# A change to a kernel

A Trainium2 kernel in raw Bass. Each change is traced through the code before it is run; then its result is given, and at the end why.

## The inputs

From the reference program:

~~~python
D_MODEL = 1024
BATCH = 1
SEQ = 256
DEPTH = 1
GRID_W = 64
CTX_LEN = 256
HEAD_DIM = 64
ROPE_THETA = 10000.0
NORM_EPS = 1e-6
Q_BLOCK = 128
DIFF_HEADS = 4
DIFF_V_DIM = 2 * HEAD_DIM
DIFF_WIDTH = DIFF_HEADS * DIFF_V_DIM
GQA_Q_HEADS = 8
GQA_KV_HEADS = 2
GQA_GROUP = GQA_Q_HEADS // GQA_KV_HEADS
GQA_WIDTH = GQA_Q_HEADS * HEAD_DIM
MIX_WIDTH = DIFF_WIDTH + GQA_WIDTH
GQA_KV_WIDTH = GQA_KV_HEADS * HEAD_DIM
IN_COLS = 3 * DIFF_WIDTH + GQA_WIDTH + 2 * GQA_KV_WIDTH
_IN_SPLITS = (DIFF_WIDTH, 2 * DIFF_WIDTH, 3 * DIFF_WIDTH,
              3 * DIFF_WIDTH + GQA_WIDTH, 3 * DIFF_WIDTH + GQA_WIDTH + GQA_KV_WIDTH)
PEER_HEADS = 8
PEER_N_KEYS = 128
PEER_N_EXPERTS = PEER_N_KEYS * PEER_N_KEYS
PEER_QUERY_DIM = 256
PEER_HALF = PEER_QUERY_DIM // 2
PEER_TOPK = 16
PEER_CHUNK = 128
CONV_WIDTH = 512
CONV_K = 31
HGRN_HEADS = 4
HGRN_DK = 128
HGRN_DV = 128
HGRN_KW = HGRN_HEADS * HGRN_DK
HGRN_VW = HGRN_HEADS * HGRN_DV
CHUNK = 64
MEM_LEN = 256
XA_HEADS = 4
TOP_K = 2
def setup_inputs(seed=0):
    out = dict(first_inputs(seed))
    for name, value in second_inputs(seed + 1).items():
        if name != "x":
            out[name + "_2"] = value
    return out
def setup_inputs(seed=0):
    import zlib
    import numpy as np
    out = dict(_drawn_inputs(seed))
    spreads = {}
    factors = {'norm1_g': 5.014,
     'norm2_g': 5.535,
     'diff_lq1': 8.0,
     'diff_subln_g': 2.946,
     'gqa_q_norm_g': 8.0,
     'gqa_k_norm_g': 8.0,
     'norm_mix_g_2': 3.256,
     'conv_ln_g_2': 25.837,
     'conv_ln_b_2': 28.834,
     'hgrn_onorm_g_2': 7.222,
     'norm_xa_g_2': 8.0,
     'norm_mem_g_2': 4.026,
     'router_group_b_2': 64.0,
     'router_expert_b_2': 29.304,
     'final_norm_g_2': 7.861,
     'diff_lq2': 2.9,
     'conv_b_2': 8.0,
     'norm_ffn_g_2': 8.0,
     'router_group_w_2': 2.99,
     'router_expert_w_2': 2.887,
     'moe_w_gate_2': 2.777}
    for name, (base, spread) in spreads.items():
        noise = np.random.default_rng([zlib.crc32(name.encode()), seed]).standard_normal(out[name].shape)
        drawn = base * np.exp(spread * noise) if base else spread * noise
        out[name] = jnp.asarray(drawn.astype(out[name].dtype))
    for name, factor in factors.items():
        out[name] = (out[name] * factor).astype(out[name].dtype)
    return out
~~~

## The kernel

This version passes the check below. Parts that the changes do not touch are left out, as marked.

~~~python
import math
from contextlib import ExitStack
import numpy as np
import concourse.bass as bass
from concourse import mybir
F32 = mybir.dt.float32
F32R = mybir.dt.float32r
U32 = mybir.dt.uint32
I32 = mybir.dt.int32
ALU = mybir.AluOpType
ACT = mybir.ActivationFunctionType
AX = mybir.AxisListType.X
P = 128
D = 1024
KT = D // P
T = 256
TT = T // P
# ... lines 18 to 84 left out
for _n, _w in (("ident", 128), ("iota", 128), ("ones", 128), ("before", 128), ("halves", 128), ("swap", 128),
# ... lines 86 to 98 left out
FAMILIES = {
    "vector_marks": (("cs_zeroed", 1), ("eps_ready", 1), ("ones_ready", 1), ("sq1_summed", 2), ("picks_ready", 1), ("lprod_ready", 1), ("gs1_ready", 1), ("gk_normed", 1), ("rest_taken", 1), ("mod_taken", 1), ("od_normed", 1), ("pair_ident_ready", 1), ("od1_normed", 1), ("memn_ready", 1), ("fg2_ready", 1), ("fg_mix_ready", 1), ("lbd_ready", 1), ("h3_lo_ready", 1), ("f_ready", 1), ("kk_ready", 1), ("conv_ready", 1), ("conv_centred", 1), ("conv_normed", 1), ("router_scaled", 1), ("bias5_ready", 1), ("logitT_ready", 1), ("chosen_ready", 1),),
    "scalar_marks": (("cs_ready", 1), ("mod_rows_taken", 4), ("lam_exp", 1), ("h3_hi_ready", 1), ("lb_ready", 1), ("logf_ready", 1), ("ms2_taken", 1), ("cross_ready", 1), ("exp5_ready", 1),),
    "tensor_marks": (("mod1_ready", 1), ("lam_sums", 1), ("cross_mm", 1), ("logits_mm", 1), ("logits_turned", 1), ("places_mm", 1),),
# ... lines 103 to 106 left out
    "exponentials_ready": (("exp_ready", 32), ("xexp_ready", 4)),
    "squares_ready": (("sq1_ready", 2), ("sqg_ready", 5), ("sqo_ready", 1), ("sq2_ready", 8), ("sqo1_ready", 1), ("sq2b_ready", 1), ("sqm_ready", 1), ("sqx_ready", 8), ("sqh_ready", 2), ("sqc_ready", 1), ("sqn_ready", 8), ("part5_ready", 2), ("ss5_ready", 1)),
# ... lines 109 to 115 stand in the diff
}
FAMILY, BASE = {}, {}
# ... lines 118 to 122 left out
def base(name):
    return BASE[name]
def build(nc, t):
    ctx = ExitStack()
    with ctx:
# ... lines 128 to 133 left out
        def S(name):
            name = FAMILY.get(name, name)
            if name not in sems:
                sems[name] = ctx.enter_context(nc.semaphore(name))
            return sems[name]
        def three(ap, n):
            return ap.rearrange("p (a b) -> p a b", a=n)
# ... lines 141 to 147 left out
        X = sb("X", KT * T)
        H = sb("H", KT * T)
# ... lines 150 to 152 left out
        small, work = misc[:, 0:2300], misc[:, 2300:6396]
        bank = [ctx.enter_context(nc.psum_tensor(f"bank{i}", [P, 512], F32)) for i in range(8)]
# ... lines 155 to 160 left out
        def area(start, cols):
            return big[:, start:start + cols]
        ident, ones, halves, swap = cst("ident"), cst("ones"), cst("halves"), cst("swap")
        Xv, Hv = three(X[:], KT), three(H[:], KT)
# ... lines 165 to 230 left out
        gathered = [area(18432 + 2 * UNIT * i, 2 * UNIT) for i in range(GATHERS)]
        ring_parts, big_parts = (
# ... lines 233 to 239 stand in the diff
        eps2 = small[:, 659:660]
        up = area(0, 4 * (CONV_K - 1 + T)).rearrange("p (c t) -> p c t", c=4)
# ... lines 242 to 261 left out
        first_parts = [nc.alloc_sbuf_tensor_at(f"first{i}_parts", [P, cols], F32R, offset=place_of[where] + 4 * a).ap()
# ... lines 263 to 283 left out
        xmx, xnmx, xrs, xri = (small[:, 1532 + 8 * i:1540 + 8 * i] for i in range(4))
        w_exp = [area(20480, 12288), area(8192, 12288)]
# ... lines 286 to 292 stand in the diff
        ffn_g = work[:, 0:1024]
        hg = three(area(4096, 1024), KT)
        hg_spent = area(4096, 1024)
        y_hi, y_lo = (big_parts[:, a:a + 1024] for a in (6144, 5120))
        sel, selw = three(area(7168, 256), TT), three(area(7424, 256), TT)
        selT = big_parts[:, 7680:7936]
        w_slot = small[:, 136:137]
        silu, hid = small[:, 140:652], small[:, 652:1164]
        hidT = three(small[:, 1164:1676], 4)
        fin_g = const[:, 256:1280]
        x5 = three(work[:, 2048:4096], TT)
        chosen, weight, place = (three(small[:, 1700 + 64 * i:1764 + 64 * i], TT) for i in range(3))
        r_w = three(small[:, 1892:2180], KT)
# ... lines 306 to 315 left out
        most, rnd = rr[:, 20:21], rr[:, 21:22]
        rounds = rr[:, 22:23].bitcast(I32)
        ss5, ri5 = rr[:, 24:26], rr[:, 26:28]
# ... lines 319 to 321 left out
        fin_part = rr[:, 32:36]
# ... lines 323 to 372 left out
        def _(sp):
# ... lines 374 to 421 left out
            for m in range(RING, PAIRS2):
# ... lines 423 to 431 left out
                if m == 32:
                    sp.dma_start(ffn_g, t["ffn_g"].broadcast_to([P, D])).then_inc(S("router_in"), 16)
                if m == 12:
                    sp.dma_start(r_w.rearrange("p k n -> p (k n)"), t["router_w"]).then_inc(S("router_in"), 16)
# ... lines 436 to 457 left out
            sp.wait_ge(S("h_tok_ready"), base("h_tok_ready") + 3)
# ... lines 459 to 468 left out
            sp.wait_ge(S("places_mm"), base("places_mm") + 1)
            sp.dma_start(fin_g, t["final_g"].broadcast_to([P, D])).then_inc(S("final_in"), 16)
# ... lines 471 to 478 left out
            with sp.If(n > 1):
                with sp.Fori(1, n) as r:
                    with sp.Fori(0, 3) as i:
                        for f in range(PHASES):
                            load_again(r * 16 + i * PHASES + f, i * PHASES + f, f)
# ... lines 484 to 489 stand in the diff
        def _(pool):
# ... lines 491 to 504 left out
        def _(act):
            chain = [0]
            def link(ins):
                chain[0] += 1
                ins.then_inc(S("act_own"), 1)
                act.wait_ge(S("act_own"), chain[0])
            act.wait_ge(S("c_in"), 16)
            act.wait_ge(S("cs_zeroed"), base("cs_zeroed") + 1)
            act.activation(cs32[:, :, 0:2], three(cT, KT), ACT.Silu).then_inc(S("cs_ready"), 1)
# ... lines 514 to 518 left out
            act.activation(sq[:, :, T:2 * T], Xv, ACT.Square).then_inc(S("sq1_ready"), 1)
            act.wait_ge(S("ctx_in"), 16)
            act.activation(sq[:, :, 0:T], ctxT, ACT.Square).then_inc(S("sq1_ready"), 1)
            act.wait_ge(S("ss1_ready"), base("ss1_ready") + 1)
            act.wait_ge(S("eps_ready"), base("eps_ready") + 1)
            act.activation(rs1, bank[6][:], ACT.Sqrt, scale=1.0 / D, bias=eps).then_inc(S("std1_ready"), 1)
            for n in range(4):
                first_done(act, "mod", 4 * n + 3)
                act.activation(mod_rows[:, n * 512:(n + 1) * 512], bank[n][:], ACT.Copy).then_inc(S("mod_rows_taken"), 1)
# ... lines 528 to 536 left out
            for half in range(2):
                c = slice(4 * half, 4 * half + 4)
                act.activation(hAll_hi[:, c, :], hAll[:, c, :], ACT.Copy).then_inc(S("hAll_hi_ready"), 1)
            def lead_in(m):
# ... lines 541 to 545 left out
                act.activation(high_of(m), split_unit(m), ACT.Copy).then_inc(S("in_hi_ready"), 1)
# ... lines 547 to 550 left out
            for n, (what, i) in enumerate(W_IN_UNITS):
# ... lines 552 to 555 left out
                if what == "gq":
                    act.activation(sq[:, 2 + i // 2, (i % 2) * T:(i % 2 + 1) * T], src, ACT.Square).then_inc(S("sqg_ready"), 1)
                    act.activation(dst[what](i), src, ACT.Copy, scale=v("gq_g")).then_inc(S("win_taken"), 1)
                else:
                    act.activation(dst[what](i), src, ACT.Copy).then_inc(S("win_taken"), 1)
                for m in LEAD_AT.get(n, ()):
                    lead_in(m)
                if (what, i) == ("gk", 0):
                    act.wait_ge(S("win_taken"), n + 1)
                    act.activation(sq[:, 0, :], gkT, ACT.Square).then_inc(S("sqg_ready"), 1)
# ... lines 566 to 573 left out
                if n == 13:
                    act.wait_ge(S("rest_summed"), 1)
                    act.activation(rest_rows, bank[7][:], ACT.Copy).then_inc(S("rest_rows_taken"), 1)
# ... lines 577 to 580 left out
            def exps(i):
                slot = P_slot(i)
                for r in range(2):
# ... lines 584 to 587 left out
                    act.activation(Pb[:, slot, r, :], bank[score_bank(i, r)][:], ACT.Exp, scale=score_scale(i, r),
                                   bias=nmx[:, c:c + 1], accum_out=rsum[:, c:c + 1]).then_inc(S("exp_ready"), 1)
# ... lines 590 to 650 left out
            def gate_exp(s):
                act.wait_ge(S("best_ready"), s + 1)
                act.activation(gate[:, s % 2, :], best[:, s % 2, :], ACT.Exp, bias=gmax[:, s % 2:s % 2 + 1],
                               accum_out=gsum[:, s % 2:s % 2 + 1]).then_inc(S("gate_exp"), 1)
# ... lines 655 to 802 left out
            for lev in range(LEVELS + 2):
# ... lines 804 to 806 left out
                if lev == 0:
# ... lines 808 to 810 left out
                    act.activation(rs2n[:, P:T], bank[6][:, 0:P], ACT.Copy).then_inc(S("ms2_taken"), 1)
# ... lines 812 to 818 left out
            act.activation(cross, three(bank[7][:], 4), ACT.Copy).then_inc(S("cross_ready"), 1)
            for n in range(2):
# ... lines 821 to 823 left out
                act.activation(sqh[:, 2 * n:2 * n + 2, :].rearrange("p h t -> p (h t)"), bank[6 + n][:], ACT.Square).then_inc(S("sqh_ready"), 1)
            act.wait_ge(S("conv_centred"), base("conv_centred") + 1)
            act.activation(sqc, cv, ACT.Square).then_inc(S("sqc_ready"), 1)
            take2([("gr", 4)])
            act.wait_ge(S("varc_ready"), base("varc_ready") + 1)
            act.activation(rstdc, bank[5][:, 0:T], ACT.Sqrt, scale=1.0 / CC, bias=eps).then_inc(S("stdc_ready"), 1)
            for n in range(2):
                act.wait_ge(S("ssh_ready"), base("ssh_ready") + n + 1)
                act.activation(rsh[:, n * 512:(n + 1) * 512], bank[6 + n][:], ACT.Sqrt, scale=1.0 / P, bias=eps).then_inc(S("stdh_ready"), 1)
            act.wait_ge(S("ms2_taken"), base("ms2_taken") + 1)
            act.activation(rs2n, rs2n, ACT.Sqrt, scale=1.0 / D, bias=eps).then_inc(S("std2n_ready"), 1)
            take2([("gr", 5)])
            act.wait_ge(S("conv_normed"), base("conv_normed") + 1)
            for i in range(4):
                act.activation(cv[:, i, :], cv[:, i, :], ACT.Silu, scale=v("conv_ln_g", i), bias=v("conv_ln_b", i)).then_inc(S("conv_act"), 1)
            act.wait_ge(S("conv_act"), 4)
            act.activation(cv_hi, cv, ACT.Copy).then_inc(S("cv_hi_ready"), 1)
            take2([("gr", i) for i in (6, 7)])
            for n in range(2):
                act.wait_ge(S("och_normed"), 2 * n + 2)
                act.activation(och_hi[:, 2 * n:2 * n + 2, :], och[:, 2 * n:2 * n + 2, :], ACT.Copy).then_inc(S("och_hi_ready"), 1)
# ... lines 845 to 847 left out
            for i in range(4):
                lead2(22 + i)
                act.wait_ge(S("merged"), i + 1)
                act.activation(mix_hi[:, 2 * i:2 * i + 2, :], gcs[:, 2 * i:2 * i + 2, :], ACT.Copy).then_inc(S("mix_hi_ready"), 1)
            for k in range(KT):
                if k < KT - 1:
                    lead2(26 + k)
                act.wait_ge(S("x3_ready"), base("x3_ready") + k + 1)
                act.activation(sqn[:, k, :], Xv[:, k, :], ACT.Square).then_inc(S("sqn_ready"), 1)
                act.activation(h_hi[:, k, :], Xv[:, k, :], ACT.Copy, scale=v("norm_xa_g", k)).then_inc(S("h4_hi_ready"), 1)
# ... lines 858 to 860 left out
            act.activation(rsn, bank[6][:, 0:T], ACT.Sqrt, scale=1.0 / D, bias=eps).then_inc(S("stdn_ready"), 1)
# ... lines 862 to 868 left out
            def take_xPT(h):
                act.wait_ge(S("xPT_mm"), h + 1)
                act.activation(xPT[:, h, :, :].rearrange("p k q -> p (k q)"), bank[6 + h % 2][:], ACT.Copy).then_inc(S("xPT_ready"), 1)
# ... lines 872 to 875 left out
            def take_values(h):
                act.wait_ge(S("xpv_ready"), base("xpv_ready") + h + 1)
                act.activation(h_hi[:, 2 * h:2 * h + 2, :], three(second_bank("xq", 4 + h)[:], 2), ACT.Copy).then_inc(S("xo_hi_ready"), 1)
# ... lines 879 to 894 left out
                lead2(m)
            def take_turned(half, sums):
# ... lines 897 to 909 stand in the diff
            for tt in range(TT):
# ... lines 911 to 917 stand in the diff
            act.wait_ge(S("rounds_ready"), 1)
# ... lines 919 to 935 stand in the diff
                    silu_of(r * 16 + i)
                    take_gathered(r * 16 + i + 1)
                    take_y(r * 16 + i)
                silu_of(r * 16 + 15)
# ... lines 940 to 958 stand in the diff
            at = [0]
# ... lines 960 to 1624 left out
                    pe.wait_ge(S("xo_lo_ready"), base("xo_lo_ready") + i + 1)
                project_split([("xo", i)], h_hi, h_lo, ("xo_hi_ready", base("xo_hi_ready") + 4), ("xo_lo_ready", base("xo_lo_ready") + 4))
# ... lines 1627 to 1641 stand in the diff
            for i in range(1, 7):
                outputs(i)
                turn_tokens(i - 1)
            for k in range(6):
                route(k)
            outputs(7)
# ... lines 1648 to 1681 stand in the diff
            gather(0)
            pe.wait_ge(S("rounds_ready"), 1)
            n = pe.value_load(rounds[0:1, :], min_val=1, max_val=4)
            def both(out, slots, weights, k, n):
                for a in range(2):
                    c = slice(a * CAP, (a + 1) * CAP)
                    last = nc.tensor.matmul(out[c, :], slots[:, c], weights[a], start=(k == 0), stop=(k == n - 1))
                return last
# ... lines 1690 to 1694 left out
            def gate_up(q, r, m, f):
                pe.wait_ge(S("hg_ready"), q + 1)
                for g in range(4):
# ... lines 1698 to 1722 stand in the diff
                for g in range(4, 6):
                    places = [three(x, 2) for x in landed(r, m, f, g)]
                    for b in range(2):
                        if g == 4 and not last_pair:
# ... lines 1727 to 1733 stand in the diff
                gate_up(q, r, m, f)
                scatter(q - 1)
# ... lines 1736 to 1738 left out
            with pe.Fori(0, n) as r:
# ... lines 1740 to 1749 left out
                pe.wait_ge(S("selT_ready"), q0 + 15)
# ... lines 1751 to 1754 left out
                pe.wait_ge(S("selT_ready"), q0 + 16)
                for b in range(2):
# ... lines 1757 to 1765 stand in the diff
        @block.vector
        def _(dve):
            chain = [0]
            def link(ins):
                chain[0] += 1
                ins.then_inc(S("dve_own"), 1)
                dve.wait_ge(S("dve_own"), chain[0])
# ... lines 1773 to 1776 left out
            for side in (1, 0):
                dve.wait_ge(S("sq1_ready"), base("sq1_ready") + 2 - side)
                a = slice(side * T, (side + 1) * T)
                dve.reduce_sum(sq_sum[:, a], sq[:, :, a].rearrange("p k t -> p t k"), AX).then_inc(S("sq1_summed"), 1)
            dve.wait_ge(S("const_in"), 16)
            dve.reduce_sum(group_sum, ident.rearrange("p (j m) -> p m j", j=4)[:, 0:2, :], AX)
            dve.tensor_copy(group_pick, ident.rearrange("p (j m) -> p m j", j=4)[:, 0, :]).then_inc(S("picks_ready"), 1)
# ... lines 1784 to 1786 left out
            link(dve.reciprocal(rs1, rs1))
# ... lines 1788 to 1791 left out
            link(dve.tensor_tensor(hAll[:, :, T:2 * T], Xv, wide(rs1[:, T:2 * T], KT), ALU.mult))
            dve.wait_ge(S("mod1_ready"), base("mod1_ready") + 1)
            link(dve.tensor_tensor(mod3[:, 0:16, :], three(bank[7][:, 0:32], 16), each(v("b_mod", 0, 16), 2), ALU.add))
# ... lines 1795 to 1799 left out
            for k in range(KT):
                dve.tensor_scalar(hAll[:, k, T:2 * T], hAll[:, k, T:2 * T], gs_x[:, k:k + 1], mod3[:, k, 0:1],
                                  ALU.mult, ALU.add).then_inc(S("h_x_ready"), 1)
# ... lines 1803 to 1822 left out
            def rope(x, n):
# ... lines 1824 to 1831 left out
                dve.tensor_tensor(x, rt[:, 0, 0:n, :], rt[:, 1, 0:n, :], ALU.add).then_inc(S("rope_done"), 1)
                dve.wait_ge(S("rope_done"), i + 1)
            def rest_in(m):
                dve.wait_ge(S("in_hi_ready"), m + 1)
                dve.tensor_tensor(split_unit(m, ring_parts), split_unit(m), high_of(m), ALU.subtract).then_inc(S("in_lo_ready"), 1)
            for n in range(3):
                mod_pair()
                if n in (0, 1):
                    c = slice(4 * n, 4 * n + 4)
                    dve.wait_ge(S("hAll_hi_ready"), n + 1)
                    dve.tensor_tensor(hAll_lo[n], hAll[:, c, :], hAll_hi[:, c, :], ALU.subtract).then_inc(S("hAll_lo_ready"), 1)
# ... lines 1843 to 1983 left out
            def dot(b):
# ... lines 1985 to 1988 left out
                dve.scalar_tensor_tensor(u, u, 1.0, x_pairs[b // (BLOCKS // 2)][:, b % 2, :], ALU.mult, ALU.mult,
                                         accum_out=dots[:, b % 32:b % 32 + 1]).then_inc(S("dot_ready"), 1)
# ... lines 1991 to 2183 left out
            dve.tensor_tensor(cv, cv, wide(mean, 4), ALU.subtract).then_inc(S("conv_centred"), 1)
# ... lines 2185 to 2190 left out
            for n in range(2):
# ... lines 2192 to 2197 left out
                if n == 0:
                    dve.wait_ge(S("cv_hi_ready"), base("cv_hi_ready") + 1)
                    dve.tensor_tensor(cv_lo, cv, cv_hi, ALU.subtract).then_inc(S("cv_lo_ready"), 1)
            for n in range(2):
                dve.wait_ge(S("och_hi_ready"), base("och_hi_ready") + n + 1)
                dve.tensor_tensor(och_lo[:, 2 * n:2 * n + 2, :], och[:, 2 * n:2 * n + 2, :], och_hi[:, 2 * n:2 * n + 2, :],
                                  ALU.subtract).then_inc(S("och_lo_ready"), 1)
            dve.wait_ge(S("std2n_ready"), base("std2n_ready") + 1)
            link(dve.reciprocal(rs2n, rs2n))
            def mix_rest(i):
                dve.wait_ge(S("mix_hi_ready"), base("mix_hi_ready") + i + 1)
                dve.tensor_tensor(mix_lo[:, 2 * i:2 * i + 2, :], gcs[:, 2 * i:2 * i + 2, :], mix_hi[:, 2 * i:2 * i + 2, :],
                                  ALU.subtract).then_inc(S("mix_lo_ready"), 1)
            for i in range(4):
# ... lines 2212 to 2214 left out
                for k in (2 * i, 2 * i + 1):
                    dve.scalar_tensor_tensor(Xv[:, k, :], Xv[:, k, :], v("final_norm_g", k), rs2n, ALU.mult, ALU.mult).then_inc(S("x2n_ready"), 1)
            for i in range(4):
# ... lines 2218 to 2220 left out
                dve.tensor_tensor(gcs[:, 2 * i:2 * i + 2, :], gcs[:, 2 * i:2 * i + 2, :], grs[:, 2 * i:2 * i + 2, :], ALU.add).then_inc(S("merged"), 1)
# ... lines 2222 to 2225 left out
            dve.wait_ge(S("x2n_ready"), base("x2n_ready") + KT)
            dve.wait_ge(S("router_in"), 32)
            dve.tensor_tensor(r_w, r_w, each(v("norm_ffn_g", 0, 8), 36), ALU.mult).then_inc(S("router_scaled"), 1)
            for i in range(8):
                second_done(dve, "mix", i)
                dve.tensor_tensor(Xv[:, i, :], second_bank("mix", i)[:, 0:T], Xv[:, i, :], ALU.add).then_inc(S("x3_ready"), 1)
                dve.wait_ge(S("h4_hi_ready"), base("h4_hi_ready") + i + 1)
                dve.wait_ge(S("x3_ready"), base("x3_ready") + i + 1)
                dve.scalar_tensor_tensor(h_lo[:, i, :], Xv[:, i, :], v("norm_xa_g", i), h_hi[:, i, :], ALU.mult, ALU.subtract).then_inc(S("h4_lo_ready"), 1)
# ... lines 2235 to 2249 left out
            def x_normalise(h):
                c = slice(2 * h, 2 * h + 2)
                dve.wait_ge(S("xexp_ready"), base("xexp_ready") + h + 1)
                link(dve.reciprocal(xri[:, c], xrs[:, c]))
                dve.tensor_tensor(xP[:, h, :, :], xP[:, h, :, :], each(xri[:, c], T), ALU.mult).then_inc(S("xP_ready"), 1)
            def values_rest(h):
                dve.wait_ge(S("xo_hi_ready"), base("xo_hi_ready") + h + 1)
                dve.tensor_tensor(h_lo[:, 2 * h:2 * h + 2, :], three(second_bank("xq", 4 + h)[:], 2), h_hi[:, 2 * h:2 * h + 2, :],
                                  ALU.subtract).then_inc(S("xo_lo_ready"), 1)
# ... lines 2259 to 2274 left out
            for i in range(8):
                second_done(dve, "xo", i)
                dve.tensor_tensor(Xv[:, i, :], second_bank("xo", i)[:, 0:T], Xv[:, i, :], ALU.add).then_inc(S("x4_ready"), 1)
                if i < 6:
                    rest2(42 + i)
# ... lines 2280 to 2307 stand in the diff
                ins = dve.max(gm8[:, tt, :], g8[:, tt, :])
            link(ins)
            for tt in range(TT):
                dve.max_index(gi8[:, tt, :], gm8[:, tt, :], g8[:, tt, :])
            link(dve.tensor_tensor(gex, logit[:, :, 0:GROUPS], gm8[:, :, 0:1].broadcast_to([P, TT, GROUPS]), ALU.subtract))
# ... lines 2313 to 2318 left out
            for tt in range(TT):
                ins = dve.reduce_sum(i8[:, tt, :], prod[:, tt, :, :].rearrange("p g e -> p e g"), AX)
# ... lines 2321 to 2327 left out
            dve.tensor_tensor(e21.unsqueeze(2), em8[:, :, 1:2], em8[:, :, 0:1], ALU.subtract).then_inc(S("shifted5"), 1)
            link(dve.tensor_copy(eif, ei8[:, :, 0:2]))
            dve.scalar_tensor_tensor(eid, gif.broadcast_to([P, TT, TOP_K]), float(PER_GROUP), eif, ALU.mult, ALU.add).then_inc(S("eid_ready"), 1)
            dve.wait_ge(S("eid_ready"), 1)
            oh, ohw, picked = (three(scr[:, a:a + 64], TT) for a in (0, 72, 184))
            for tt in range(TT):
                dve.tensor_scalar(chosen[:, tt, :], cst("iota")[:, 0:EXPERTS], eid[:, tt, 0:1], None, ALU.is_equal)
                ins = dve.tensor_scalar(oh[:, tt, :], cst("iota")[:, 0:EXPERTS], eid[:, tt, 1:2], None, ALU.is_equal)
            link(ins)
            dve.tensor_tensor(chosen, chosen, oh, ALU.add).then_inc(S("chosen_ready"), 1)
            dve.tensor_scalar(cmp4, cst("iota")[:, 0:4], float(CAP), None, ALU.mult)
            dve.wait_ge(S("chosen_ready"), base("chosen_ready") + 1)
# ... lines 2340 to 2349 stand in the diff
                    for a in range(2):
                        e = slice(2 * p + a, 2 * p + a + 1) if isinstance(p, int) else bass.ds(p * 2 + a, 1)
                        ins = nc.vector.tensor_scalar(out[:, tt, a * CAP:(a + 1) * CAP], iota_cap, place[:, tt, e], scale[:, tt, e],
# ... lines 2353 to 2359 stand in the diff
            dve.wait_ge(S("exp5_ready"), base("exp5_ready") + 1)
            link(dve.reduce_sum(gsm, gex, AX))
            link(dve.scalar_tensor_tensor(den, e21, 1.0, gsm, ALU.add, ALU.mult))
            link(dve.reciprocal(w12[:, :, 0], den))
# ... lines 2364 to 2368 left out
            link(dve.tensor_tensor(weight, weight, ohw, ALU.add))
# ... lines 2370 to 2374 left out
            def middle(q, p, moved=None):
                one_hot(selw, weight, p).then_inc(S("selw_ready"), 1)
                if moved is not None:
                    dve.wait_ge(S("selw_ready"), q + 1)
                    nc.vector.tensor_scalar(place, place, -float(CAP), None, ALU.add).then_inc(S("place_moved"), 1)
                    dve.wait_ge(S("place_moved"), moved)
# ... lines 2381 to 2416 stand in the diff
        a = a.T
        return np.ascontiguousarray(a.reshape(-1, P, a.shape[1]).transpose(1, 0, 2)).reshape(P, -1)
# ... lines 2419 to 2439 left out
    for n, k in (("lam_q", "q"), ("lam_k", "k")):
        vec[n] = np.zeros((P, 2), np.float32)
# ... lines 2442 to 2447 left out
    first = {"mod": tiles(g["w_mod"][0]), "dq": w_in[0:4], "dk": w_in[4:8], "dv": w_in[8:12], "gq": tiles(gq),
# ... lines 2449 to 2454 left out
    o["first"][15:17] = tiles(g["w_in"][0][:, 1024:1536], 2 * P)
# ... lines 2456 to 2494 left out
        half = 1 << lev
# ... lines 2496 to 2514 left out
~~~

## The check

Each version is built for the chip and then run in the instruction-level simulator with its race detector on. The run must end, and the outputs must be finite and agree with the reference within bounds. A version can fail by a data race, a semaphore race, a deadlock, NaN or inf, wrong values, a read of memory that it has not written, or a refusal by the build. The simulator fills memory that was never written with NaN and refuses most reads of bytes that still belong to an earlier tile.

## Change 1, to the kernel above

~~~diff
--- before.py
+++ after.py
@@ -109,7 +109,7 @@
     "deviation_ready": (("std1_ready", 1), ("stdg_ready", 2), ("stdo_ready", 1), ("std2_ready", 1), ("stdo1_ready", 1), ("std2b_ready", 1), ("stdm_ready", 1), ("stdx_ready", 1), ("stdc_ready", 1), ("stdh_ready", 2), ("std2n_ready", 1), ("stdn_ready", 1), ("std5_ready", 2), ("part5_scaled", 2), ("std6_ready", 2)),
     "sums_ready": (("ss1_ready", 1), ("ssg_ready", 2), ("sso_ready", 1), ("ss2_ready", 1), ("sso1_ready", 1), ("ss2b_ready", 1), ("ssm_ready", 1), ("ssx_ready", 1), ("ms2_ready", 1), ("meanc_ready", 1), ("varc_ready", 1), ("ssh_ready", 2), ("ssn_ready", 1)),
     "h_ready": (("h_x_ready", 8), ("H3_ready", 8), ("xq_taken", 8), ("h_tok_ready", 3)),
-    "x_ready": (("x1_ready", 16), ("x2_ready", 8), ("x2n_ready", 8), ("x3_ready", 8), ("x4_ready", 8), ("x5_ready", 4)),
+    "x_ready": (("x1_ready", 16), ("x2_ready", 8), ("x2n_ready", 8), ("x3_ready", 8), ("x4_ready", 8), ("x5_ready", 5)),
     "high_parts_ready": (("cv_hi_ready", 1), ("och_hi_ready", 2), ("mix_hi_ready", 4), ("h4_hi_ready", 8), ("xo_hi_ready", 4)),
     "low_parts_ready": (("cv_lo_ready", 1), ("och_lo_ready", 2), ("mix_lo_ready", 4), ("h4_lo_ready", 8), ("xo_lo_ready", 4)),
     "vectors_in": (("mem_in", 16), ("masks_in", 16), ("final_in", 16)),
@@ -233,7 +233,6 @@
             nc.alloc_sbuf_tensor_at(f"{name}_parts", [P, cols], F32R, offset=place_of[name]).ap()
             for name, cols in (("ring", RING * 2 * UNIT), ("big", P * T)))
         fg2, gain2 = three(misc[:, 700:1724], KT), small[:, 668:676]
-        zeros = small[:, 136:648]
         sqx0, sqx1 = three(H[:, UNIT:2 * UNIT], KT), three(area(18432, UNIT), KT)
         rsx = area(13440, 256)
         rs2n = area(18048, 256)
@@ -286,7 +285,7 @@
         slot_at = [[w[:, 2048 * s:2048 * (s + 1)] for w in w_exp] for s in range(6)]
         slot_at += [[ring[:, 4096 * a + 2048 * s:4096 * a + 2048 * (s + 1)] for a in range(2)] for s in range(2)]
         slot_at += [[H[:], work[:, 2048:4096]], [X[:], work[:, 0:2048]]]
-        h_tok, x_tok = three(area(0, 2048), TT), three(area(2048, 2048), TT)
+        h_tok = three(area(0, 2048), TT)
         x_turned = [bank[b][:] for b in range(4, 8)]
         junk5 = three(area(4096, 2048), 4)
         logitT = area(6144, 256)
@@ -484,6 +483,7 @@
                     load_again(r * 16 + 15, 15, 0)
             for tt in range(TT):
                 sp.wait_ge(S("out_ready"), tt + 1)
+                sp.wait_ge(S("out_scaled"), tt + 1)
                 sp.dma_start(t["out"][tt * P:(tt + 1) * P, :], x5[:, tt, :]).then_inc(S("out_written"), 16)
             sp.wait_ge(S("out_written"), 16 * TT)
         @block.gpsimd
@@ -897,13 +897,7 @@
                 act.wait_ge(S("x_turned"), half + 1)
                 for tt in range(TT):
                     act.activation(junk5[:, 2 * half + tt, :], x_turned[2 * tt + half], ACT.Square, accum_out=sums[:, tt:tt + 1]).then_inc(S("ss5_tok"), 1)
-            def copy_turned(half):
-                if half == 1:
-                    act.wait_ge(S("h_tok_ready"), base("h_tok_ready") + 2)
-                for tt in range(TT):
-                    act.activation(x_tok[:, tt, half * 512:(half + 1) * 512], x_turned[2 * tt + half], ACT.Copy).then_inc(S("x_tok_ready"), 1)
             take_turned(0, first5)
-            copy_turned(0)
             act.activation(spare5[:, 0:1], eps, ACT.Sqrt)
             take_turned(1, second5)
             act.wait_ge(S("bias5_ready"), base("bias5_ready") + 1)
@@ -911,7 +905,6 @@
                 act.wait_ge(S("ss5_tok"), 3 + tt)
                 act.activation(ss5[:, tt:tt + 1], second5[:, tt:tt + 1], ACT.Sqrt, scale=1.0 / D, bias=bias5[:, tt:tt + 1]).then_inc(S("std5_ready"), 1)
             act.activation(spare5[:, 1:2], eps, ACT.Exp)
-            copy_turned(1)
             act.wait_ge(S("shifted5"), 2)
             act.activation(gex, gex, ACT.Exp)
             act.activation(e21, e21, ACT.Exp).then_inc(S("exp5_ready"), 1)
@@ -919,17 +912,17 @@
             n = act.value_load(rounds[0:1, :], min_val=1, max_val=4)
             def silu_of(q):
                 act.wait_ge(S("gate_mm"), q + 1)
-                nc.scalar.activation(silu, bank[4][:], ACT.Silu).then_inc(S("silu_ready"), 1)
+                nc.scalar.activation(silu, bank[0][:], ACT.Silu).then_inc(S("silu_ready"), 1)
             def take_gathered(q):
                 for b in range(2):
                     act.wait_ge(S(("gather_half", "gather_mm")[b]), q + 1)
-                    nc.scalar.activation(hg[:, 4 * b:4 * b + 4, :].rearrange("p k n -> p (k n)"), bank[6 + b][:], ACT.Copy).then_inc(
+                    nc.scalar.activation(hg[:, 4 * b:4 * b + 4, :].rearrange("p k n -> p (k n)"), bank[2 + b][:], ACT.Copy).then_inc(
                         S(("hg_half", "hg_ready")[b]), 1)
             def take_y(q):
                 act.wait_ge(S("down_mm"), q + 1)
                 act.wait_ge(S("selT_ready"), q + 1)
                 for b in range(2):
-                    nc.scalar.activation(y_hi[:, 512 * b:512 * (b + 1)], bank[6 + b][:], ACT.Copy, scale=w_slot).then_inc(S("y_hi_ready"), 1)
+                    nc.scalar.activation(y_hi[:, 512 * b:512 * (b + 1)], bank[2 + b][:], ACT.Copy, scale=w_slot).then_inc(S("y_hi_ready"), 1)
             with act.Fori(0, n) as r:
                 take_gathered(r * 16)
                 with act.Fori(0, EXPERTS // 2 - 1) as i:
@@ -940,19 +933,24 @@
                 take_y(r * 16 + 15)
             act.activation(fin_part[:, 2:3], eps, ACT.Sqrt)
             for tt in range(TT):
-                act.wait_ge(S("x5_ready"), base("x5_ready") + tt + 1)
-                act.activation(hg_spent[:, tt * 512:(tt + 1) * 512], x5[:, tt, 0:512], ACT.Square, accum_out=fin_part[:, tt:tt + 1]).then_inc(S("part5_ready"), 1)
+                act.wait_ge(S("round_done0"), n)
+                if tt == 1:
+                    act.wait_ge(S("x5_ready"), base("x5_ready") + 1)
+                act.activation(hg_spent[:, tt * 512:(tt + 1) * 512], bank[4 + 2 * tt][:], ACT.Square, accum_out=fin_part[:, tt:tt + 1]).then_inc(S("part5_ready"), 1)
                 act.wait_ge(S("part5_ready"), base("part5_ready") + tt + 1)
                 act.activation(fin_part[:, tt:tt + 1], fin_part[:, tt:tt + 1], ACT.Identity, scale=1.0 / D, bias=eps).then_inc(S("part5_scaled"), 1)
             for tt in range(TT):
                 if tt == 0:
                     act.wait_ge(S("ss5_first"), 1)
                 else:
-                    act.wait_ge(S("x5_ready"), base("x5_ready") + tt + 3)
-                    act.activation(hg_spent[:, tt * 512:(tt + 1) * 512], x5[:, tt, 512:1024], ACT.Square, accum_out=ss5[:, tt:tt + 1]).then_inc(S("ss5_ready"), 1)
+                    act.wait_ge(S("round_done1"), n)
+                    act.activation(hg_spent[:, tt * 512:(tt + 1) * 512], bank[5 + 2 * tt][:], ACT.Square, accum_out=ss5[:, tt:tt + 1]).then_inc(S("ss5_ready"), 1)
                     act.wait_ge(S("ss5_ready"), base("ss5_ready") + 1)
                 act.wait_ge(S("part5_scaled"), base("part5_scaled") + tt + 1)
                 act.activation(ss5[:, tt:tt + 1], ss5[:, tt:tt + 1], ACT.Sqrt, scale=1.0 / D, bias=fin_part[:, tt:tt + 1]).then_inc(S("std6_ready"), 1)
+            for tt in range(TT):
+                act.wait_ge(S("x5_ready"), base("x5_ready") + 4 + tt)
+                act.activation(x5[:, tt, 0:512], x5[:, tt, 0:512], ACT.Copy, scale=ri5[:, tt:tt + 1]).then_inc(S("out_scaled"), 1)
         @block.tensor
         def _(pe):
             pair = [0]
@@ -1627,15 +1625,14 @@
             def turn_tokens(k):
                 pe.wait_ge(S("x4_ready"), base("x4_ready") + k + 1)
                 for tt in range(TT):
-                    last = nc.tensor.transpose(bank[4 + 2 * tt + k // 4][:, (k % 4) * P:(k % 4 + 1) * P], Xv[:, k, tt * P:(tt + 1) * P], ident)
+                    last = nc.tensor.matmul(bank[4 + 2 * tt + k // 4][:, (k % 4) * P:(k % 4 + 1) * P], Xv[:, k, tt * P:(tt + 1) * P], ident,
+                                            start=(k % 4 == 0), stop=(k % 4 == 3), skip_group_check=True)
                 if k % 4 == 3:
                     last.then_inc(S("x_turned"), 1)
             def route(k):
                 if k == 0:
-                    pe.wait_ge(S("x_tok_ready"), 2)
-                    pe.wait_ge(S("h_tok_ready"), base("h_tok_ready") + 1)
                     pe.wait_ge(S("router_scaled"), base("router_scaled") + 1)
-                last = nc.tensor.matmul(bank[4][0:36, 0:T], r_w[:, k, :], Xv[:, k, :], start=(k == 0), stop=(k == KT - 1))
+                last = nc.tensor.matmul(bank[0][0:36, 0:T], r_w[:, k, :], Xv[:, k, :], start=(k == 0), stop=(k == KT - 1))
                 if k == KT - 1:
                     last.then_inc(S("logits_mm"), 1)
             outputs(0)
@@ -1648,34 +1645,23 @@
             for k in (6, 7):
                 turn_tokens(k)
                 route(k)
-            def add_zeros(b, first=False):
-                nc.tensor.matmul(bank[b][:], zeros[:, 0:P], zeros, start=first, stop=False, skip_group_check=True)
-            pe.wait_ge(S("zeros5_ready"), 1)
-            for b in range(4):
-                add_zeros(b, first=True)
-                if b == 0:
-                    pe.wait_ge(S("logitT_ready"), base("logitT_ready") + 1)
-                    for tt in range(TT):
-                        last = nc.tensor.transpose(bank[6][:, 36 * tt:36 * tt + 36], logitT[0:36, tt * P:(tt + 1) * P], ident[0:36, 0:36])
-                    last.then_inc(S("logits_turned"), 1)
-            add_zeros(0)
-            add_zeros(1)
+            pe.wait_ge(S("logitT_ready"), base("logitT_ready") + 1)
+            for tt in range(TT):
+                last = nc.tensor.transpose(bank[2][:, 36 * tt:36 * tt + 36], logitT[0:36, tt * P:(tt + 1) * P], ident[0:36, 0:36])
+            last.then_inc(S("logits_turned"), 1)
             pe.wait_ge(S("chosen_ready"), base("chosen_ready") + 1)
             before = cst("before")
-            nc.tensor.matmul(bank[4][:, 0:32], before, chosen[:, 0, :], start=True, stop=True)
-            nc.tensor.matmul(bank[4][:, 32:64], ones, chosen[:, 0, :], start=True, stop=False)
-            nc.tensor.matmul(bank[4][:, 32:64], before, chosen[:, 1, :], start=False, stop=True)
-            nc.tensor.matmul(bank[4][:, 64:96], ones, chosen[:, 0, :], start=True, stop=False)
-            nc.tensor.matmul(bank[4][:, 64:96], ones, chosen[:, 1, :], start=False, stop=True).then_inc(S("places_mm"), 1)
-            add_zeros(2)
-            add_zeros(3)
+            nc.tensor.matmul(bank[0][:, 0:32], before, chosen[:, 0, :], start=True, stop=True)
+            nc.tensor.matmul(bank[0][:, 32:64], ones, chosen[:, 0, :], start=True, stop=False)
+            nc.tensor.matmul(bank[0][:, 32:64], before, chosen[:, 1, :], start=False, stop=True)
+            nc.tensor.matmul(bank[0][:, 64:96], ones, chosen[:, 0, :], start=True, stop=False)
+            nc.tensor.matmul(bank[0][:, 64:96], ones, chosen[:, 1, :], start=False, stop=True).then_inc(S("places_mm"), 1)
             pe.wait_ge(S("h_tok_ready"), base("h_tok_ready") + 3)
-            pe.wait_ge(S("x_tok_ready"), 4)
             def gather(q):
                 pe.wait_ge(S("sel_ready"), q + 1)
                 for k in range(KT):
                     for tt in range(TT):
-                        last = nc.tensor.matmul(bank[6 + k // 4][:, (k % 4) * P:(k % 4 + 1) * P], h_tok[:, tt, k * P:(k + 1) * P],
+                        last = nc.tensor.matmul(bank[2 + k // 4][:, (k % 4) * P:(k % 4 + 1) * P], h_tok[:, tt, k * P:(k + 1) * P],
                                                 sel[:, tt, :], start=(tt == 0), stop=(tt == TT - 1))
                     if k % 4 == 3:
                         last.then_inc(S(("gather_half", "gather_mm")[k // 4]), 1)
@@ -1698,25 +1684,25 @@
                     places = [three(x, 4) for x in landed(r, m, f, g)]
                     for k in range(4):
                         n = 4 * (g % 2) + k
-                        last = both(bank[4 + g // 2], hg[:, n, :], [x[:, k, :] for x in places], n, KT)
+                        last = both(bank[g // 2], hg[:, n, :], [x[:, k, :] for x in places], n, KT)
                     last.then_inc(S(("gate_half", "gate_mm", "up_half", "up_mm")[g]), 1)
             def scatter(q):
                 pe.wait_ge(S("y_lo_ready"), q * 2 + 2)
                 for tt in range(TT):
                     for b in range(2):
                         c = slice(512 * b, 512 * (b + 1))
-                        nc.tensor.matmul(bank[2 * tt + b][:], selT[:, tt * P:(tt + 1) * P], y_hi[:, c],
+                        nc.tensor.matmul(bank[4 + 2 * tt + b][:], selT[:, tt * P:(tt + 1) * P], y_hi[:, c],
                                          start=False, stop=False, skip_group_check=True)
-                        nc.tensor.matmul(bank[2 * tt + b][:], selT[:, tt * P:(tt + 1) * P], y_lo[:, c],
+                        nc.tensor.matmul(bank[4 + 2 * tt + b][:], selT[:, tt * P:(tt + 1) * P], y_lo[:, c],
                                          start=False, stop=False, skip_group_check=True)
             def turn(q):
                 pe.wait_ge(S("hid_ready"), q + 1)
                 for k in range(4):
-                    last = nc.tensor.transpose(bank[4][:, k * P:(k + 1) * P], hid[:, k * P:(k + 1) * P], ident)
+                    last = nc.tensor.transpose(bank[0][:, k * P:(k + 1) * P], hid[:, k * P:(k + 1) * P], ident)
                 last.then_inc(S("turn_mm"), 1)
                 pe.wait_ge(S("selw_ready"), q + 1)
                 for tt in range(TT):
-                    last = nc.tensor.transpose(bank[5][:, tt * P:(tt + 1) * P], selw[:, tt, :], ident)
+                    last = nc.tensor.transpose(bank[1][:, tt * P:(tt + 1) * P], selw[:, tt, :], ident)
                 last.then_inc(S("selT_mm"), 1)
             def down(q, r, m, f, last_pair=False):
                 pe.wait_ge(S("hidT_ready"), q + 1)
@@ -1727,7 +1713,7 @@
                             pe.wait_ge(S(("hg_half", "hg_ready")[b]), q + 2)
                         for k in range(2):
                             n = 2 * (g - 4) + k
-                            last = both(bank[6 + b], hidT[:, n, :], [w[:, k, 512 * b:512 * (b + 1)] for w in places], n, 4)
+                            last = both(bank[2 + b], hidT[:, n, :], [w[:, k, 512 * b:512 * (b + 1)] for w in places], n, 4)
                     last.then_inc(S(("down_half", "down_mm")[g - 4]), 1)
             def expert_pair(q, r, m, f):
                 pe.wait_ge(S("selT_ready"), q)
@@ -1757,9 +1743,9 @@
                     c = slice(512 * b, 512 * (b + 1))
                     pe.wait_ge(S("y_lo_ready"), q0 * 2 + (31 + b))
                     for tt in range(TT):
-                        nc.tensor.matmul(bank[2 * tt + b][:], selT[:, tt * P:(tt + 1) * P], y_hi[:, c],
+                        nc.tensor.matmul(bank[4 + 2 * tt + b][:], selT[:, tt * P:(tt + 1) * P], y_hi[:, c],
                                          start=False, stop=False, skip_group_check=True)
-                        last = nc.tensor.matmul(bank[2 * tt + b][:], selT[:, tt * P:(tt + 1) * P], y_lo[:, c],
+                        last = nc.tensor.matmul(bank[4 + 2 * tt + b][:], selT[:, tt * P:(tt + 1) * P], y_lo[:, c],
                                                 start=False, stop=True, skip_group_check=True)
                     last.then_inc(S(f"round_done{b}"), 1)
                 gather(q0 + 16)
@@ -2280,28 +2266,26 @@
                 if i == 7:
                     dve.memset(g8, -3.0e38)
                 if i == 5:
-                    dve.wait_ge(S("x_tok_ready"), 2)
+                    dve.wait_ge(S("ss5_tok"), 2)
                     dve.wait_ge(S("router_in"), 48)
                     for tt in range(TT):
                         ins = dve.tensor_tensor(h_tok[:, tt, 0:512], x_turned[2 * tt], ffn_g[:, 0:512], ALU.mult)
                     ins.then_inc(S("h_tok_ready"), 1)
-                if i == 1:
-                    dve.memset(zeros, 0.0).then_inc(S("zeros5_ready"), 1)
                 if i == 6:
                     dve.wait_ge(S("ss5_tok"), 2)
                     dve.tensor_scalar(bias5, first5, 1.0 / D, EPS, ALU.mult, ALU.add).then_inc(S("bias5_ready"), 1)
             dve.wait_ge(S("logits_mm"), base("logits_mm") + 1)
-            dve.tensor_copy(logitT[0:36, :], bank[4][0:36, 0:T]).then_inc(S("logitT_ready"), 1)
+            dve.tensor_copy(logitT[0:36, :], bank[0][0:36, 0:T]).then_inc(S("logitT_ready"), 1)
             dve.wait_ge(S("ss5_tok"), 3)
             dve.tensor_tensor(h_tok[:, 0, 512:], x_turned[1], ffn_g[:, 512:], ALU.mult).then_inc(S("h_tok_ready"), 1)
             dve.wait_ge(S("std5_ready"), base("std5_ready") + 2)
             link(dve.reciprocal(ri5, ss5))
             dve.wait_ge(S("logits_turned"), base("logits_turned") + 1)
             for tt in range(TT):
-                turned, r = bank[6][:, 36 * tt:36 * tt + 36], ri5[:, tt:tt + 1]
+                turned, r = bank[2][:, 36 * tt:36 * tt + 36], ri5[:, tt:tt + 1]
                 dve.scalar_tensor_tensor(g8[:, tt, 0:GROUPS], turned[:, 0:GROUPS], r, r_b[:, 0:GROUPS], ALU.mult, ALU.add)
             for tt in range(TT):
-                turned, r = bank[6][:, 36 * tt:36 * tt + 36], ri5[:, tt:tt + 1]
+                turned, r = bank[2][:, 36 * tt:36 * tt + 36], ri5[:, tt:tt + 1]
                 ins = dve.scalar_tensor_tensor(logit[:, tt, :], turned, r, r_b, ALU.mult, ALU.add)
             link(ins)
             for tt in range(TT):
@@ -2340,10 +2324,10 @@
             for tt in range(TT):
                 ins = dve.tensor_scalar(picked[:, tt, :], chosen[:, tt, :], ri5[:, tt:tt + 1], None, ALU.mult)
             link(ins)
-            dve.wait_ge(S("x_tok_ready"), 4)
-            dve.tensor_tensor(h_tok[:, 1, 512:], x_tok[:, 1, 512:], ffn_g[:, 512:], ALU.mult).then_inc(S("h_tok_ready"), 1)
+            dve.wait_ge(S("ss5_tok"), 4)
+            dve.tensor_tensor(h_tok[:, 1, 512:], x_turned[3], ffn_g[:, 512:], ALU.mult).then_inc(S("h_tok_ready"), 1)
             dve.wait_ge(S("places_mm"), base("places_mm") + 1)
-            link(dve.tensor_copy(place, three(bank[4][:, 0:64], TT)))
+            link(dve.tensor_copy(place, three(bank[0][:, 0:64], TT)))
             iota_cap = cst("iota")[:, 0:CAP]
             def one_hot(out, scale, p):
                 for tt in range(TT):
@@ -2353,7 +2337,7 @@
                                                       ALU.is_equal, ALU.mult)
                 return ins
             one_hot(sel, picked, 0).then_inc(S("sel_ready"), 1)
-            link(dve.reduce_max(most, bank[4][:, 64:96], AX))
+            link(dve.reduce_max(most, bank[0][:, 64:96], AX))
             link(dve.tensor_scalar(cmp4, cmp4, most, None, ALU.is_lt))
             link(dve.reduce_sum(rnd, cmp4, AX))
             dve.tensor_copy(rounds, rnd).then_inc(S("rounds_ready"), 1)
@@ -2381,36 +2365,38 @@
                     select(q + 1, 0)
                 dve.wait_ge(S("silu_ready"), q + 1)
                 dve.wait_ge(S("up_mm"), q + 1)
-                nc.vector.tensor_tensor(hid, silu, bank[5][:], ALU.mult).then_inc(S("hid_ready"), 1)
+                nc.vector.tensor_tensor(hid, silu, bank[1][:], ALU.mult).then_inc(S("hid_ready"), 1)
                 dve.wait_ge(S("turn_mm"), q + 1)
-                nc.vector.tensor_copy(hidT.rearrange("p k n -> p (k n)"), bank[4][:]).then_inc(S("hidT_ready"), 1)
+                nc.vector.tensor_copy(hidT.rearrange("p k n -> p (k n)"), bank[0][:]).then_inc(S("hidT_ready"), 1)
                 dve.wait_ge(S("selT_mm"), q + 1)
-                nc.vector.tensor_scalar(selT, bank[5][:, 0:T], 0.0, None, ALU.is_gt)
-                nc.vector.reduce_sum(w_slot, bank[5][:, 0:T], AX).then_inc(S("selT_ready"), 1)
+                nc.vector.tensor_scalar(selT, bank[1][:, 0:T], 0.0, None, ALU.is_gt)
+                nc.vector.reduce_sum(w_slot, bank[1][:, 0:T], AX).then_inc(S("selT_ready"), 1)
                 for b in range(2):
                     c = slice(512 * b, 512 * (b + 1))
                     dve.wait_ge(S("y_hi_ready"), q * 2 + b + 1)
-                    nc.vector.scalar_tensor_tensor(y_lo[:, c], bank[6 + b][:], w_slot, y_hi[:, c], ALU.mult, ALU.subtract).then_inc(S("y_lo_ready"), 1)
+                    nc.vector.scalar_tensor_tensor(y_lo[:, c], bank[2 + b][:], w_slot, y_hi[:, c], ALU.mult, ALU.subtract).then_inc(S("y_lo_ready"), 1)
             with dve.Fori(0, n) as r:
                 q0 = r * 16
                 with dve.Fori(0, EXPERTS // 2 - 1) as i:
                     select(q0 + i + 1, i + 1)
                     middle(q0 + i, i)
                 middle(q0 + 15, 15, moved=r + 1)
-            for half in range(2):
-                dve.wait_ge(S(f"round_done{half}"), n)
-                for tt in range(TT):
-                    h_ = slice(half * 512, (half + 1) * 512)
-                    dve.tensor_tensor(x5[:, tt, h_], bank[2 * tt + half][:], x_tok[:, tt, h_], ALU.add).then_inc(S("x5_ready"), 1)
-                    if (half, tt) == (1, 0):
-                        dve.wait_ge(S("x5_ready"), base("x5_ready") + 3)
-                        dve.scalar_tensor_tensor(silu, x5[:, 0, h_], 1.0, x5[:, 0, h_], ALU.mult, ALU.mult,
-                                                 accum_out=ss5[:, 0:1]).then_inc(S("ss5_first"), 1)
+            dve.wait_ge(S("round_done0"), n)
             dve.wait_ge(S("final_in"), base("final_in") + 16)
+            for tt in (1, 0):
+                if tt == 0:
+                    dve.wait_ge(S("part5_ready"), base("part5_ready") + 1)
+                dve.tensor_tensor(x5[:, tt, 0:512], bank[4 + 2 * tt][:], fin_g[:, 0:512], ALU.mult).then_inc(S("x5_ready"), 1)
+            dve.wait_ge(S("round_done1"), n)
+            dve.tensor_copy(x5[:, 0, 512:], bank[5][:]).then_inc(S("x5_ready"), 1)
+            dve.wait_ge(S("x5_ready"), base("x5_ready") + 3)
+            dve.scalar_tensor_tensor(silu, x5[:, 0, 512:], 1.0, x5[:, 0, 512:], ALU.mult, ALU.mult, accum_out=ss5[:, 0:1]).then_inc(S("ss5_first"), 1)
             for tt in range(TT):
                 dve.wait_ge(S("std6_ready"), base("std6_ready") + tt + 1)
-                link(dve.reciprocal(ri5[:, tt:tt + 1], ss5[:, tt:tt + 1]))
-                dve.scalar_tensor_tensor(x5[:, tt, :], x5[:, tt, :], ri5[:, tt:tt + 1], fin_g, ALU.mult, ALU.mult).then_inc(S("out_ready"), 1)
+                dve.reciprocal(ri5[:, tt:tt + 1], ss5[:, tt:tt + 1]).then_inc(S("x5_ready"), 1)
+                dve.wait_ge(S("x5_ready"), base("x5_ready") + 4 + tt)
+                dve.scalar_tensor_tensor(x5[:, tt, 512:], (x5[:, 0, 512:], bank[7][:])[tt], ri5[:, tt:tt + 1], fin_g[:, 512:], ALU.mult, ALU.mult).then_inc(
+                    S("out_ready"), 1)
 def lay_out(inputs):
     g = {k: np.asarray(a) for k, a in inputs.items()}
     def features(a):
~~~

### Trace

1. Inventory, in diff order.
- `FAMILIES`: `x5_ready` goes from 4 to 5 and is last in `x_ready`.
- `zeros` and `x_tok` are removed.
- SP: each output DMA also waits on `out_scaled`.
- ACT: `copy_turned` goes (semaphore `x_tok_ready`). Silu reads bank 0; gathers and y are read from banks 2 and 3. The tail squares banks 4, 6, 7 and scales the first half of `x5`.
- PE: `turn_tokens` becomes matmuls by `ident` into banks 4 to 7. Router and places use bank 0, turned logits bank 2, `add_zeros` goes. Gather and down use 2 and 3, gate/hid turn 0, up/selT 1, scatter 4 to 7.
- DVE: `x_tok_ready` waits become `ss5_tok`, the memset goes, bank numbers follow, and the tail is rewritten.

2. Does the residual land correctly in PSUM? `matmul(bank[4 + 2 * tt + k // 4][...], Xv[:, k, tt * P:...], ident, start=(k % 4 == 0), ...)` gives `Xv.T @ ident`, tokens on 128 partitions. For k=0, banks 4 and 6 have columns 0:128 written with start, so all bits of four quadrants are cleared. For k=1, 2, 3, columns 128:512 have clear bits, so they are overwritten and their bits set. For k=4, banks 5 and 7 do the same. The Trainium skill's PSUM page states that the clear covers the whole 2 KiB bank, and a later start in that bank would be harmful; only k=0 or k=4 starts there. After k=7 every bit of the four banks is set.

3. Does anything restart these banks before scatter? `route` writes `bank[0][0:36, 0:T]`, the logit transposes `bank[2]`, places `bank[0][:, 0:96]`, gather `bank[2 + k // 4]`, gate and up `bank[g // 2]` (0, 1), `turn` 0 and 1, down `bank[2 + b]`. None is 4 to 7. Scatter uses `start=False`, so the first pair adds to x and the later pairs and rounds add on. The total is x plus the expert output, what `x_tok` plus the old banks gave.

4. Do readers of banks 4 to 7 finish before scatter, and do ACT and DVE collide there? ACT squares bank 4, 6 after `x_turned` 1 and 5, 7 after 2, with `ss5_tok` reaching 1, 2, 3, 4. DVE reads 4 and 6 after `ss5_tok` 2, bank 5 after 3, bank 7 after 4. Each bank is read by DVE only when ACT has left it. The last DVE read brings `h_tok_ready` to 3, for which PE waits before `gather(0)`; scatter is later still. That wait covers ACT's reads too, through `ss5_tok` 4.

5. The removed waits: `route(0)` loses `x_tok_ready` 2 and `h_tok_ready` 1, which guarded bank 4. Bank 0 instead needs its xo output drained. The loop reaches `turn_tokens(5)`, which waits for `x4_ready` base + 6, so outputs 0 to 5 have been read. Outputs 6 and 7 are open: `route(0..5)` is followed by `outputs(7)`. The definition of `second_bank` is left out. Outputs 2 to 7 already ran between token turns in banks 4 to 7, which suggests that xo lives in 0 to 3. A cycle of four from 0 would put 6 in bank 2 and 7 in bank 3. This mapping is not printed, so it remains the open risk.

6. Bank 2 and 3 next: the logit transposes come after `turn_tokens(7)`, hence `x4_ready` base + 8, so all xo banks are read. They wait for `logitT_ready`, meaning bank 0 was read before places. Places wait for `chosen_ready`, and DVE read bank 2 for `g8` and `logit` before that. `gather(0)` overwrites bank 2 after `sel_ready` 1, later on DVE. `reduce_max(most, bank[0][:, 64:96])` comes before `rounds_ready`, for which PE waits before gate matmuls touch bank 0.

7. Is there a cycle? DVE at i=5 waits for `ss5_tok` 2, which needs `turn_tokens(3)`, which needs `x4_ready` 4; DVE has issued six by then. `ss5_tok` 4 needs `turn_tokens(7)`, needing `x4_ready` 8, also past. ACT no longer waits for `h_tok_ready` 2 before the exponentials. No cycle appears. All printed waits and increments of `x_tok_ready` and `zeros5_ready` are gone.

8. Loop, trips q=0, 7, 15: silu takes bank 0 after `gate_mm`, DVE takes bank 1 after `up_mm`, and `turn` writes bank 0 only after `hid_ready`, which follows silu and the bank 1 read. Down overwrites 2 and 3 after `hg_half`/`hg_ready` q+2 or later uses with their old waits. It is a consistent renumbering by 4 (4→0, 5→1, 6→2, 7→3; 0..3→4..7).

9. Tail, first halves. ACT tt=0 waits for `round_done0` n and squares bank 4, raising `part5_ready`. DVE meanwhile multiplies bank 6 by `fin_g` into `x5[:, 1, 0:512]`, raising `x5_ready` to 1. DVE waits for `part5_ready` base + 1 before bank 4; ACT waits for `x5_ready` base + 1 before bank 6. The two exchange banks without overlap. PE then writes only 5, 7, 2, 3. Does either side wait in a circle? Neither first access depends on the other, so no.

10. Tail, second halves. After `round_done1` n, DVE copies bank 5 (`x5_ready` 3), waits for 3, and squares into `silu` with `ss5[:, 0:1]`. ACT squares bank 7, a different bank. DVE reads bank 7 only after `std6_ready` base + 2, which follows ACT's square. Both `part5_scaled` increments precede both `std6_ready` ones, matching the family order.

11. Does `x5_ready` count to five? Two products, one copy, two reciprocals: 1, 2, 3, 4, 5, all by DVE, and base values do not move because the entry is last. Each reciprocal is waited for at base + 4 + tt by DVE itself, which the Trainium skill's VectorE page requires, since DRAIN does not make a same-engine scalar read safe.

12. ACT's scaling waits for the same 4 + tt, so `ri5[:, tt]` and `x5[:, tt, 0:512]` (increments 1 and 2) are written. DVE writes columns 512: of the same row meanwhile, disjoint bytes. SP waits for both `out_ready` and `out_scaled`, tt+1 each. Every output byte is then (x·g)·ri, as before.

13. Legality: each DVE instruction has one PSUM tensor, `(x5[:, 0, 512:], bank[7][:])[tt]` picks one operand, and `ACT.Copy` with a [P,1] scale already occurs in `take_y`. `hg_spent` is written after `round_done0` n, when all gate and up reads of `hg` are complete, since matmuls complete in order. `fin_g` is covered by `final_in`. ACT's n comes from its own `value_load`. One semaphore is new, two leave.

14. Weighing: no fault is met on printed lines. The riskiest new access is the accumulation onto the token banks, closed by `start=(k % 4 == 0)` together with `h_tok_ready` base + 3. The residue is the unprinted xo bank map against `route` in bank 0; were it wrong, values or a conflict would fail. The forecast is a pass.

Verdict before the run: it passes the check (chance of passing: 86 in 100).

### Result

The version passed the check. It also gave the right result on a Trainium2 chip.

## Why change 1 passed

A near version failed with a data race:

~~~text
PsumBankConflict: PSUM bank conflict (core 0): DVE READ(bank4) and the earlier Activation READ(bank4) both use PSUM bank 4, partitions 0-31, and nothing orders them: the earlier instruction is Activation instruction #1294 and engine DVE is only synchronized with Activation instructions through #1292.
Prior Instruction I-4815 : ACT Activation wait:S[round_done0]>=R[Activation_tmp_load_misc_4758] out=[dt.float32@big_set+4096:[[32768, 128], [1, 512]], dt.float32@misc_set+2248:[[6396, 128], [1, 1]]] in=[dt.float32@bank4_set:[[512, 128], [1, 512]], 0, 1, 0] func=ActivationFunctionType.Square  update:S[squares_ready]++1
[cut]
~~~

From that version to this one:

~~~diff
--- before.py
+++ after.py
@@ -935,4 +935,6 @@
             for tt in range(TT):
                 act.wait_ge(S("round_done0"), n)
+                if tt == 1:
+                    act.wait_ge(S("x5_ready"), base("x5_ready") + 1)
                 act.activation(hg_spent[:, tt * 512:(tt + 1) * 512], bank[4 + 2 * tt][:], ACT.Square, accum_out=fin_part[:, tt:tt + 1]).then_inc(S("part5_ready"), 1)
                 act.wait_ge(S("part5_ready"), base("part5_ready") + tt + 1)
@@ -2383,4 +2385,6 @@
             dve.wait_ge(S("final_in"), base("final_in") + 16)
             for tt in (1, 0):
+                if tt == 0:
+                    dve.wait_ge(S("part5_ready"), base("part5_ready") + 1)
                 dve.tensor_tensor(x5[:, tt, 0:512], bank[4 + 2 * tt][:], fin_g[:, 0:512], ALU.mult).then_inc(S("x5_ready"), 1)
             dve.wait_ge(S("round_done1"), n)
~~~

The easiest place to break is the tail after `round_done0`. `ACT` squares bank 4 and then bank 6, while `DVE` multiplies bank 6 and then bank 4 by `fin_g`. Both engines start on the same semaphore. Their opposite order alone promises nothing: a fast engine could reach the other's bank.

Two waits close it. `dve.wait_ge(S("part5_ready"), base("part5_ready") + 1)` holds the bank 4 product until the bank 4 square is complete. `act.wait_ge(S("x5_ready"), base("x5_ready") + 1)` holds the bank 6 square until the bank 6 product is complete. Each first access needs neither wait, so no cycle forms.

The near version lacks both. Its message names a `DVE READ(bank4)` against an Activation read: instruction #1294, a `Square` waiting on `round_done0`, while `DVE` was ordered only through #1292. That is the pair which the `part5_ready` wait orders. The mirrored conflict on bank 6 is not run separately.

The rule comes from the message and from the Trainium skill's PSUM page alike: two engines on one bank and quadrant collide even when both only read.

The last half banks are also ordered. `ACT` alone squares bank 7, and `DVE` reads it after `std6_ready` base + 2. `DVE` alone reads bank 5.

The trace in hindsight. The forecast was right. Step 9 decided it: it paired both exchange waits with banks 4 and 6 and ruled out a circle, exactly what the near version lacks. Steps 2 to 4 closed the accumulation and step 10 the second halves. One sentence of step 12 is loose: before the change every byte was (x·ri)·g. Now only the first halves are (x·g)·ri, while the second halves keep (x·ri)·g. The two differ only in rounding, so the forecast stands. 

Step 5 rested on left-out lines: the definition of `second_bank` is not printed, and the cycle of four was a guess. The passing result settles only that the xo outputs and `route` in bank 0 did not clash; it does not confirm that exact map. Step 14 ranked the accumulation as riskiest, while the near version broke at the tail exchange that step 9 had closed.

To carry over. When a change makes ScalarE and VectorE both read finished PSUM banks in place of an SBUF copy, list each bank's readers and find a completion wait between them. A shared start semaphore with opposite bank orders does not keep two reads apart.
